# A change to a kernel

A Trainium2 kernel in raw Bass. Each change is traced through the code before it is run; then its result is given, and at the end why.

## The inputs

From the reference program:

~~~python
D_MODEL = 1024
BATCH = 1
SEQ = 128
DEPTH = 2
DEC_BATCH = 1
DEC_SEQ = 256
PAST_LEN = 128
GRID_W = 64
CHUNK = 128
Q_BLOCK = 128
EPS = 1e-6
ALPHA = (2 * DEPTH) ** 0.25
BETA = (8 * DEPTH) ** -0.25
W_A = D_MODEL // 2
DK_A = 64
DV_A = 64
H_A = W_A // DV_A
HD_B = 64
H_B = (D_MODEL // 2) // HD_B
KV_B = H_B // 4
ROPE_THETA = 10000.0
D_INNER = 2 * D_MODEL
HD_C = 64
H_C = D_INNER // HD_C
NG_C = 4
HPG_C = H_C // NG_C
D_STATE = 128
CONV_W = 3
CONV_CH = D_INNER + 2 * NG_C * D_STATE
D_FF = 2816
N_EXPERTS = 8
TOP_K = 2
D_FF_E = 1408
MIX_SIZES = (W_A, W_A, W_A, W_A, 4 * H_A, H_B * HD_B, KV_B * HD_B, KV_B * HD_B)
SSD_SIZES = (D_INNER, CONV_CH, 2 * H_C)
kernel_name = 'hybrid_mlstm_gqa_ssd_moe_diffusion_step'
~~~

The reference program's inputs, by name, type and shape:

~~~text
x_prompt: float32 [1, 128, 1024]
x_sample: float32 [1, 256, 1024]
cache_k_l0: float32 [1, 128, 2, 64]
cache_v_l0: float32 [1, 128, 2, 64]
state_mlstm_c_l0: float32 [1, 2, 8, 64, 64]
state_mlstm_n_l0: float32 [1, 2, 8, 64]
state_mlstm_m_l0: float32 [1, 2, 8]
state_ssd_l1: float32 [1, 2, 32, 64, 128]
c: float32 [1, 1024]
c_ctx: float32 [1024]
ada_w_l0: float32 [1024, 6144]
ada_b_l0: float32 [6144]
mix_w_in_l0: float32 [1024, 2848]
mlstm_gate_b_l0: float32 [4, 8]
mlstm_norm_g_l0: float32 [512]
q_norm_g_l0: float32 [64]
k_norm_g_l0: float32 [64]
mix_w_out_l0: float32 [1024, 1024]
ln1_g_l0: float32 [1024]
ln1_b_l0: float32 [1024]
ln2_g_l0: float32 [1024]
ln2_b_l0: float32 [1024]
ffn_w1_l0: float32 [1024, 2816]
ffn_w3_l0: float32 [1024, 2816]
ffn_w2_l0: float32 [2816, 1024]
ada_w_l1: float32 [1024, 6144]
ada_b_l1: float32 [6144]
ssd_w_in_l1: float32 [1024, 5184]
ssd_conv_w_l1: float32 [3, 3072]
ssd_conv_b_l1: float32 [3072]
ssd_dt_bias_l1: float32 [2, 32]
ssd_a_log_l1: float32 [2, 32]
ssd_d_l1: float32 [32]
ssd_norm_g_l1: float32 [2048]
ssd_w_out_l1: float32 [2048, 1024]
ln1_g_l1: float32 [1024]
ln1_b_l1: float32 [1024]
ln2_g_l1: float32 [1024]
ln2_b_l1: float32 [1024]
router_w_l1: float32 [1024, 8]
router_b_l1: float32 [8]
moe_w1_l1: float32 [8, 1024, 1408]
moe_w3_l1: float32 [8, 1024, 1408]
moe_w2_l1: float32 [8, 1408, 1024]
~~~

## The kernel

This version passes the check below. Parts that the changes do not touch are left out, as marked.

~~~python
from contextlib import ExitStack
import numpy as np
import concourse.bass as bass
from concourse import mybir
F32 = mybir.dt.float32
BF16 = mybir.dt.bfloat16
F32R = mybir.dt.float32r
I32 = mybir.dt.int32
ALU = mybir.AluOpType
ACT = mybir.ActivationFunctionType
X = mybir.AxisListType.X
P = 128
D = 1024
KB = D // P
TP, TS = 128, 256
T = TP + TS
C = T // P
# ... lines 18 to 20 left out
HA = 8
VA = HD + 1
H_ATT, KV = 8, 2
HC, NG, HPG, NS = 32, 4, 8, 128
FF, FE, NE = 2816, 1408, 8
FFB, FEB = FF // P, FE // P
XBCB = 24
SCALE = HD ** -0.5
# ... lines 29 to 34 stand in the diff
TOKN = 2304
ITEMS = 13
OVER = ITEMS - NE
QA, KA, VAT, KM, VM, OM = 0, 512, 640, 768, 1280, 1792
CI = {}
# ... lines 40 to 46 stand in the diff
PV = {}
# ... lines 48 to 64 left out
def ds(start, size):
    return bass.ds(start, size)
def wide(ap, axis, n):
    u = ap.unsqueeze(axis)
    shape = list(u.shape)
    shape[axis] = n
    return u.broadcast_to(shape)
def build(nc, i, o):
    ctx = ExitStack()
    with ctx:
        def sb(name, shape, dt=F32):
            return ctx.enter_context(nc.sbuf_tensor(name, shape, dt))
# ... lines 77 to 84 left out
        arena = placed("arena", [P, 12 * SLOT])
# ... lines 86 to 89 left out
        xT = sb("xT", [P, KB, T])
        uT = placed("uT", [P, KB, T])
        zT = placed("zT", [P, KB, T])
        sqT = placed("sqT", [P, KB, T])
        uT_r, sqT_r = rounded_blocks("uT"), rounded_blocks("sqT")
# ... lines 95 to 100 left out
        ps = ctx.enter_context(nc.psum_tensor("ps", [P, 8, 512], F32))
        ident = cons[:, CI["ident"][0]:CI["ident"][1]]
        def con(name, rows=P):
            return cons[0:rows, CI[name][0]:CI[name][1]]
        def pv(name, j):
            return pvec[:, PV[name][0] + j:PV[name][0] + j + 1]
        def mod(layer, which, b, grp):
            c = layer * 96 + (which * KB + b) * 2 + grp
            return mods[:, c:c + 1]
        def slot(s):
            return arena[:, s * SLOT:(s + 1) * SLOT]
        def slot_r(s):
            return ring_r[:, s * SLOT:(s + 1) * SLOT]
        class Region:
            def __init__(self, ap, at=0):
                self.ap, self.at, self.end = ap, at, ap.shape[1]
            def take(self, n, rows=P):
                assert self.at + n <= self.end, (self.at, n, self.end)
                self.at += n
                return self.ap[0:rows, self.at - n:self.at]
        class Rounded:
            def __init__(self, name, at):
                self.name, self.at = name, at
            def take(self, n):
                self.at += n
                return rounded(self.name, self.at - n, n)
# ... lines 127 to 145 left out
        sa.at = 0
        pexp = sa.take(2 * 896).rearrange("p (b n) -> p b n", b=2)
        pexpT = sa.take(2 * 896).rearrange("p (b n) -> p b n", b=2)
        sa.at = 0
        kw = sa.take(4 * 512).rearrange("p (u h d) -> p u h d", u=4, h=HA)
        sa.at = 0
# ... lines 152 to 158 left out
        gates32 = ga.take(T, 32)
# ... lines 160 to 172 left out
        gbias = sm.take(1, 32)
# ... lines 174 to 180 left out
        cols = sm.take(4 * 6 * HA).rearrange("p (q u h) -> p q u h", q=4, u=6)
# ... lines 182 to 193 left out
        stdr = sb("stdr", [P, T])
# ... lines 195 to 201 left out
        fh.at = 2 * D
# ... lines 203 to 215 left out
        xdt_end, wb.at = wb.at, xdt_at
# ... lines 217 to 220 left out
        wb.at = xdt_end
# ... lines 222 to 225 left out
        yacc = wb.take(C * 512).rearrange("p (c n) -> p c n", c=C)
# ... lines 227 to 243 left out
        rb = Region(sqT[:, :, :].rearrange("p a b -> p (a b)"))
        rdt, rda, rcum = (rb.take(2 * T, HC).rearrange("p (e t) -> p e t", e=2) for _ in range(3))
# ... lines 246 to 279 stand in the diff
        cnt = rt.take(NE)
        cmp1, cmp2 = (rt.take(C * NE * NE) for _ in range(2))
        have, order = rt.take(16), rt.take(16)
        hot = rt.take(OVER * 16)
        pp2, gg2 = (rt.take(C * 16) for _ in range(2))
# ... lines 285 to 298 stand in the diff
# ... lines 299 to 305 left out
        class Serial:
# ... lines 307 to 312 left out
            def done(self, ins, sem, count):
                ins.then_inc(sem, 1)
                self.eng.wait_ge(sem, count)
            def ready(self, ins, sem, count):
# ... lines 317 to 320 left out
        def _(sp):
# ... lines 322 to 328 left out
            def stream(name):
# ... lines 330 to 337 left out
                if loops:
                    with sp.Fori(0, loops) as it:
                        for j in range(RING):
                            sem, count = tile_done(first + j)
                            sp.wait_ge(sem, it * (RING * per) + count)
                            load(name, width, head + j, it * RING + head + j)
                for t in range(head + loops * RING, n):
                    sp.wait_ge(*tile_done(first + t - RING))
                    load(name, width, t, t)
            for name, *_ in STAGES:
                stream(name)
# ... lines 349 to 365 stand in the diff
            with sp.If(n_items > NE):
# ... lines 367 to 373 stand in the diff
                sp.wait_ge(S("x_ready"), 3 * KB + (half + 1) * KB // 2)
                sp.dma_start(o["yT"][:, b], xT[:, b, :]).then_inc(S("stored"), 16)
            sp.wait_ge(S("stored"), 32)
            sp.wait_ge(S("ctx_stored"), 16 * 4)
            sp.wait_ge(S("ssd_stored"), 16 * NG)
        @block.gpsimd
        def _(gp):
            step = Serial(gp, S("pool_step"))
            def ada_tile(layer, n, b):
                src = i[f"w_adav{layer}"]
                gp.dma_start(adaw[layer][b], src[n] if isinstance(n, int) else
                             src[ds(n, 1)].rearrange("a p n -> (a p) n")).then_inc(S(f"ada_in{b}"), 16)
            def ada_tiles(layer, n):
                base = (0, ADA_DVE)[layer]
                with gp.Fori(0, n // 2 - 1) as it:
                    for b in range(2):
                        gp.wait_ge(S("ada_used"), it * 2 + (base + b + 1))
                        ada_tile(layer, it * 2 + (b + 2), b)
# ... lines 392 to 397 stand in the diff
            gp.dma_start(cst[:, 0, :, :, :], i["c0n0"]).then_inc(S("misc_in"), 16)
            gp.dma_start(mrow, i["m0"]).then_inc(S("misc_in"), 16)
            gp.dma_start(qkg, i["qk_g"].partition_broadcast(P)).then_inc(S("misc_in"), 16)
            gp.dma_start(normg, i["mlstm_g"].partition_broadcast(P)).then_inc(S("misc_in"), 16)
            ada_tiles(0, ADA_DVE)
            def scale_x(n):
                gp.wait_ge(S("u_ready"), KB * (n + 1))
                step.done(nc.gpsimd.tensor_scalar_mul(xT[:, :, :], xT[:, :, :], ALPHA), S("ax_ready"), n + 1)
            scale_x(0)
# ... lines 407 to 412 stand in the diff
            gp.dma_start(o["new_cn"], cnew).then_inc(S("ctx_stored"), 16)
            gp.wait_ge(S("z_ready"), 1)
            gp.dma_start(crow[1], i["cond"].partition_broadcast(P)).then_inc(S("cond_in"), 16)
            gp.wait_ge(S("x_ready"), KB)
# ... lines 417 to 428 left out
            for g in range(NG):
# ... lines 430 to 449 left out
                if g:
                    gp.wait_ge(S("yn_ready"), g)
                for c in range(C):
                    step.done(nc.gpsimd.tensor_tensor(heads(yacc[:, c, :]), heads(xg[:, g, c, :]),
                                                      wide(dskip[:, hs], 2, HD), ALU.mult),
                              S("yd_ready"), C * g + c + 1)
# ... lines 456 to 463 stand in the diff
            def layer_norm(ln):
                for q in range(4):
                    act.wait_ge(S("dev_ready"), 4 * ln + q + 1)
# ... lines 467 to 472 stand in the diff
                    nc.scalar.activation(xT[:, b, :], zT[:, b, :], ACT.Identity,
                                         bias=pv("ln", (2 * ln + 1) * KB + b),
                                         scale=pv("ln", 2 * ln * KB + b)).then_inc(S("x_ready"), 1)
# ... lines 476 to 478 left out
# ... lines 479 to 486 stand in the diff
# ... lines 487 to 490 left out
            act.sem_inc(S("tok_free"), 2)
# ... lines 492 to 556 left out
            def ffn_split(it, n):
                g = FIRST["up"] + n
                act.wait_ge(ready[g % RING], it * 16 + 16 * (g // RING + 1))
                width = 2048 if n < FFB and not (isinstance(it, int) and it * RING + n >= FFB) else SLOT
                nc.scalar.activation(fwhi[n % 2][:, 0:width], slot(g % RING)[:, 0:width], ACT.Copy) \
                    .then_inc(S("ffw_hi"), 1)
# ... lines 563 to 630 left out
            for g in range(NG):
# ... lines 632 to 641 left out
                for c in range(C):
# ... lines 643 to 661 stand in the diff
# ... lines 662 to 669 left out
# ... lines 670 to 698 stand in the diff
                        act.wait_ge(S("mh_ready"), it * 4 + (f - 1))
                    nc.scalar.activation(sige[:, f % 2, :], ps[:, 2 * (f % 2), 0:FE // 4], ACT.Silu) \
                        .then_inc(S("msilu_ready"), 1)
                def hidden_hi(n):
                    f0, f1 = 4 * n, min(4 * n + 4, FEB)
                    act.wait_ge(S("mhT_mm"), it * 3 + (n + 1))
                    nc.scalar.activation(heT[:, f0:f1, :],
                                         ps[:, 4 + n, 0:(f1 - f0) * P].rearrange("p (f s) -> p f s", s=P),
# ... lines 707 to 714 stand in the diff
                silu(1)
                split(it, 5)
                split(it, 6)
                silu(2)
                split(it, 7)
                split(it, 8)
                hidden_hi(0)
                silu(3)
                split(it, 9)
                hidden_hi(1)
                hidden_hi(2)
                split(it, 10)
# ... lines 727 to 737 stand in the diff
            layer_norm(3)
        @block.vector
        def _(v):
# ... lines 741 to 753 left out
            def ada_loop(n0, n1):
                at = step.n
# ... lines 756 to 764 left out
            def modulations(layer, b0, b1, count):
                for lo, hi, src in ((b0, 2 * ADA_PE, ps[:, 5, :]), (2 * ADA_PE, b1, mods)) \
                        if layer == 0 and b0 == 0 else ((b0, b1, mods),):
                    c0, c1 = layer * 96 + 2 * lo, layer * 96 + 2 * hi
                    bias = pvec[:, PV[f"adab{layer}"][0] + lo:PV[f"adab{layer}"][0] + hi]
# ... lines 770 to 777 left out
            def modulate(layer, half, n, after=None):
                for b in range(KB):
                    if n:
                        v.wait_ge(S("x_ready"), KB * n + b + 1 - (KB if n else 0))
                    for _, t0, t1 in GROUPS:
                        grp = 0 if t0 == 0 else 1
                        u = V.tensor_scalar(uT[:, b, t0:t1], xT[:, b, t0:t1], mod(layer, 3 * half + 1, b, grp),
                                            mod(layer, 3 * half, b, grp), ALU.mult, ALU.add)
                        if grp == 0:
                            step(u)
# ... lines 788 to 799 stand in the diff
                            step(z)
                    step.done(z, S("z_ready"), KB * ln + b + 1)
                    if after:
                        after(b)
                norm_steps(ln)
            def norm_steps(ln):
                v.wait_ge(S("mean_mm"), ln + 1)
                for q in range(4):
                    step.done(V.tensor_tensor(zT[:, 2 * q:2 * q + 2, :], zT[:, 2 * q:2 * q + 2, :],
                                              wide(ps[:, 6, 0:T], 1, 2), ALU.subtract),
                              S("dev_ready"), 4 * ln + q + 1)
                v.wait_ge(S("std_ready"), ln + 1)
                step(V.reciprocal(stdr[:, :], stdr[:, :]))
                for q in range(4):
                    step.done(V.tensor_tensor(zT[:, 2 * q:2 * q + 2, :], zT[:, 2 * q:2 * q + 2, :],
                                              wide(stdr[:, :], 1, 2), ALU.mult), S("norm_ready"), 4 * ln + q + 1)
# ... lines 816 to 1015 left out
            def ffn_split(it, n):
                g = FIRST["up"] + n
                v.wait_ge(S("ffw_hi"), it * RING + (n + 1))
# ... lines 1019 to 1025 stand in the diff
                    .then_inc(S("u_lo"), 1)
            v.sem_inc(S("h_ready"), 2)
# ... lines 1028 to 1041 left out
            at = step.n
# ... lines 1043 to 1054 left out
            def after(b):
# ... lines 1056 to 1058 left out
                if b < 5:
                    for _ in range((3, 3, 3, 3, 4)[b]):
                        ada1_block(0, 6, done)
# ... lines 1062 to 1068 stand in the diff
            step(V.tensor_scalar_mul(acoef, acoef, -1.0))
# ... lines 1070 to 1154 left out
            for g in range(NG):
# ... lines 1156 to 1166 left out
                v.wait_ge(S("cb_ready"), g + 1)
# ... lines 1168 to 1178 stand in the diff
                        e, c = n // 2, 1 + n % 2
# ... lines 1180 to 1182 left out
                        step.done(V.tensor_tensor(yacc[:, c, :], yacc[:, c, :], inter1, ALU.add),
# ... lines 1184 to 1198 stand in the diff
            v.wait_ge(S("route_mm"), 1)
# ... lines 1200 to 1221 left out
            v.wait_ge(S("route_mm"), 2)
            step(V.tensor_scalar_add(ppos, ps[:, 1, 0:C * NE].rearrange("p (c e) -> p c e", c=C), 1.0))
            step(V.tensor_tensor(ppos, ppos, sel, ALU.mult))
# ... lines 1225 to 1230 stand in the diff
                step(V.tensor_copy(pp2.rearrange("p (c n) -> p c n", c=C)[:, :, NE * j:NE * j + NE], ppos))
# ... lines 1232 to 1237 left out
            step(V.tensor_tensor(hot2, wide(order, 1, OVER), wide(con("irow"), 2, 16), ALU.is_equal))
# ... lines 1239 to 1243 left out
            step(V.tensor_tensor(big2, hot2, wide(con("erow"), 1, OVER), ALU.mult))
            step(V.tensor_reduce(eover, big2, X, ALU.add))
            step(V.tensor_copy(listf[:, NE:ITEMS], eover))
            step(V.tensor_copy(listf[:, 0:NE], con("erow")[:, 0:NE]))
            step(V.memset(listf[:, ITEMS + 2:16], 0.0))
            for src, dst in ((pp2, posi), (gg2, gatei)):
                for c in range(C):
                    step(V.tensor_tensor(big2, hot2, wide(src[:, 16 * c:16 * c + 16], 1, OVER), ALU.mult))
# ... lines 1252 to 1278 stand in the diff
                    V.tensor_tensor(he[:, f * (FE // 4):(f + 1) * (FE // 4)], ps[:, 2 * (f % 2) + 1, 0:FE // 4],
                                    sige[:, f % 2, :], ALU.mult).then_inc(S("mh_ready"), 1)
                def hidden_lo(n):
                    f0, f1 = 4 * n, min(4 * n + 4, FEB)
                    v.wait_ge(S("mhT_hi"), it * 3 + (n + 1))
# ... lines 1284 to 1292 stand in the diff
                split(it, 7)
                hidden(2)
# ... lines 1295 to 1326 stand in the diff
                step.done(z, S("z_ready"), KB * 3 + b + 1)
            norm_steps(3)
        @block.tensor
        def _(pe):
            M = nc.tensor
            def ada(bank, name, t0, n, c0):
                first = FIRST[name] + t0
                with pe.Fori(0, n // RING) as it:
                    for j in range(RING):
                        g = first + j
                        pe.wait_ge(ready[g % RING], it * 16 + 16 * (g // RING + 1))
# ... lines 1338 to 1344 left out
            def layer_norm(ln, between=None):
                for b in range(KB):
                    pe.wait_ge(S("z_ready"), KB * ln + b + 1)
                    m = M.matmul(ps[:, 6, 0:T], onesm[:, :], zT[:, b, :], start=b == 0, stop=b == KB - 1)
                m.then_inc(S("mean_mm"), 1)
                if between:
                    between()
                for b in range(KB):
                    pe.wait_ge(S("sq_ready"), 4 * ln + b // 2 + 1)
                    m = M.matmul(ps[:, 7, 0:T], onesm[:, :], sqT[:, b, :], start=b == 0, stop=b == KB - 1)
                m.then_inc(S("var_mm"), 1)
# ... lines 1356 to 1641 left out
# ... lines 1642 to 1655 stand in the diff
# ... lines 1656 to 1694 left out
            for g in range(NG):
                gate_cols(g)
# ... lines 1697 to 1703 stand in the diff
# ... lines 1704 to 1736 left out
            for c in range(C):
# ... lines 1738 to 1743 left out
                if c == 1:
# ... lines 1745 to 1749 left out
                    for c0 in range(C):
                        m = M.matmul(ps[:, 1, C * NE:(C + 1) * NE], onesf[:, :], sel[:, c0, :],
# ... lines 1752 to 1769 stand in the diff
                                     stop=last and n == 2)
                    return m
                def up(s):
                    f, n = s // 2, s % 2
                    pe.wait_ge(S("split_lo"), it * MOE_TILES + (s + 1))
# ... lines 1775 to 1784 left out
                def turn_h(n, need):
                    pe.wait_ge(S("mh_ready"), it * 4 + need)
# ... lines 1787 to 1805 stand in the diff
                    for f in range(FEB):
                        if n == 0 and f % 4 == 0:
                            pe.wait_ge(S("mhT_lo"), it * 3 + (f // 4 + 1))
                        w = slice(f * 256, (f + 1) * 256)
# ... lines 1810 to 1824 stand in the diff
# ... lines 1825 to 1828 left out
def constants():
    c = np.zeros((P, NCONST), np.float32)
    def put(name, a):
        c[0:a.shape[0], CI[name][0]:CI[name][0] + a.shape[1]] = a
# ... lines 1833 to 1849 left out
    put("pm", ((np.arange(HA) // 2)[:, None] == np.arange(4)[None, :]).astype(np.float32))
# ... lines 1851 to 1856 stand in the diff
# ... lines 1857 to 1921 left out
~~~

## The check

Each version is built for the chip and then run in the instruction-level simulator with its race detector on. The run must end, and the outputs must be finite and agree with the reference within bounds. A version can fail by a data race, a semaphore race, a deadlock, NaN or inf, wrong values, a read of memory that it has not written, or a refusal by the build. The simulator fills memory that was never written with NaN and refuses most reads of bytes that still belong to an earlier tile.

## Change 1, to the kernel above

~~~diff
--- before.py
+++ after.py
@@ -29,6 +29,7 @@
 GROUPS = ((0, 0, TP), (1, TP, T))
 SLOT = 2816
 RING = 4
+MRING = 6
 MOE_TILES = 12
 PAIRS = 3
 TOKW = 288
@@ -40,7 +41,7 @@
 _at = 0
 for _n, _w in (("ident", 128), ("ropec", 128), ("ropes", 128),
                ("iota", 128), ("tri", 128), ("tie", 64), ("selp", 128), ("pm", 4), ("jrow", 16),
-               ("erow", 16), ("irow", OVER)):
+               ("erow", 16), ("irow", OVER), ("tokc", 6), ("dummy", 2)):
     CI[_n] = (_at, _at + _w)
     _at += _w
 NCONST = _at
@@ -246,34 +247,36 @@
         ra.at = 0
         xw = ra.take(4 * 512).rearrange("p (u n) -> p u n", u=4)
         ysq = ra.take(512)
-        utok = sqT_r.rearrange("p a b -> p (a b)").rearrange("p (c n) -> p c n", c=C)
-        rc = Region(zT[:, :, :].rearrange("p a b -> p (a b)"))
-        rcr = Rounded("zT", 0)
-        xe = rcr.take(D).rearrange("p (k s) -> p k s", k=KB)
-        disp = rcr.take(C * P).rearrange("p (c s) -> p c s", c=C)
-        rc.at = rcr.at
-        ye = rc.take(D)
-        comb = rc.take(T)
-        gdisp = stdr[:, :].rearrange("p (c s) -> p c s", c=C)
-        acc = uT
-        rl = Rounded("arena", RING * SLOT)
+        utok = sqT[:, :, :].rearrange("p a b -> p (a b)").rearrange("p (c n) -> p c n", c=C)
+        rs = Region(sqT[:, :, :].rearrange("p a b -> p (a b)"))
+        xrow, ye = rs.take(D), rs.take(D)
+        ytok = utok
+        xe = Rounded("zT", 0).take(D).rearrange("p (k s) -> p k s", k=KB)
+        rc = Region(zT[:, :, :].rearrange("p a b -> p (a b)"), D)
+        disp = rc.take(C * P).rearrange("p (c s) -> p c s", c=C)
+        rl = Rounded("arena", MRING * SLOT)
         whi, wlo = [], []
         for _ in range(PAIRS):
             whi.append(rl.take(SLOT))
             wlo.append(rl.take(SLOT))
-        xelo = rl.take(D).rearrange("p (k s) -> p k s", k=KB)
-        heTlo = rl.take(FEB * P).rearrange("p (f s) -> p f s", f=FEB)
-        utoklo = rl.take(C * D).rearrange("p (c n) -> p c n", c=C)
+        ru_ = Rounded("uT", 0)
+        xelo = ru_.take(D).rearrange("p (k s) -> p k s", k=KB)
+        heTlo = ru_.take(FEB * P).rearrange("p (f s) -> p f s", f=FEB)
         re_ = Region(spare[:, :])
         he = re_.take(FE)
         sige = re_.take(2 * (FE // 4)).rearrange("p (b n) -> p b n", b=2)
         heT = Rounded("spare", re_.at).take(FEB * P).rearrange("p (f s) -> p f s", f=FEB)
         re_.at += FEB * P
         posi = re_.take(C * ITEMS).rearrange("p (c i) -> p c i", c=C)
-        gatei = re_.take(C * ITEMS).rearrange("p (c i) -> p c i", c=C)
+        vals = re_.take(C * 16).rearrange("p (c i) -> p c i", c=C)
+        gatei = vals[:, :, 2:2 + ITEMS]
         listf = re_.take(16)
         routw = re_.take(KB * NE).rearrange("p (k e) -> p k e", k=KB)
         routb = re_.take(NE)
+        found = re_.take(16)
+        rowf = re_.take(1)
+        gslot = re_.take(2)
+        zeros = stdr[:, 2 * P:3 * P]
         rt = Region(spare[:, :])
         logit, sel, ppos, gate, rank, expl = (rt.take(C * NE).rearrange("p (c e) -> p c e", c=C) for _ in range(6))
         vmax, gsum = rt.take(C), rt.take(C)
@@ -285,14 +288,18 @@
         big = rt.take(C * OVER * 16)
         jover, eover = rt.take(OVER), rt.take(OVER)
         lists = sb("lists", [1, 16], I32)
+        rows_in = sb("rows_in", [P, 1], I32)
+        rows_out = sb("rows_out", [P, 1], I32)
+        u_dram = nc.dram_tensor("u_rows", (C * P + P, D), F32, kind="Internal").ap()
+        y_dram = nc.dram_tensor("y_rows", (C * P + P, D), F32, kind="Internal").ap()
         sems = {}
         def S(name):
             if name not in sems:
                 sems[name] = ctx.enter_context(nc.semaphore(name))
             return sems[name]
-        ready = [S(f"slot_ready{s}") for s in range(RING)]
+        ready = [S(f"slot_ready{s}") for s in range(MRING)]
         TILES = FIRST["ssdo"] + 8
-        moe_base = [16 * sum(t % RING == s for t in range(TILES)) for s in range(RING)]
+        moe_base = [16 * sum(s < RING and t % RING == s for t in range(TILES)) for s in range(MRING)]
         def tile_done(t):
             for name, n, _, per in STAGES:
                 if t < FIRST[name] + n:
@@ -349,17 +356,19 @@
                 if name == "ada0a":
                     sp.dma_start(xT[:, :, :], i["xT"]).then_inc(S("x_in"), 16)
             def load_expert(e, s):
-                sp.dma_start(slot(s % RING), i["w_moe"][e, s] if isinstance(e, int) else
-                             i["w_moe"][ds(e, 1), s].rearrange("a p n -> (a p) n")).then_inc(ready[s % RING], 16)
+                sp.dma_start(slot(s % MRING), i["w_moe"][e, s] if isinstance(e, int) else
+                             i["w_moe"][ds(e, 1), s].rearrange("a p n -> (a p) n")).then_inc(ready[s % MRING], 16)
             for s in range(MOE_TILES):
                 if s < RING:
                     sp.wait_ge(*tile_done(max(t for t in range(TILES) if t % RING == s)))
+                elif s < MRING:
+                    sp.wait_ge(S("y_mm"), 3 * KB)
                 else:
-                    sp.wait_ge(S("split_lo"), s - RING + 1)
+                    sp.wait_ge(S("split_lo"), s - MRING + 1)
                 load_expert(0, s)
             with sp.Fori(1, NE) as it:
                 for s in range(MOE_TILES):
-                    sp.wait_ge(S("split_lo"), it * MOE_TILES + (s - RING + 1))
+                    sp.wait_ge(S("split_lo"), it * MOE_TILES + (s - MRING + 1))
                     load_expert(it, s)
             sp.wait_ge(S("routed"), 1)
             n_items = sp.value_load(lists[0:1, ITEMS:ITEMS + 1], min_val=NE, max_val=ITEMS)
@@ -367,7 +376,7 @@
                 with sp.Fori(NE, n_items) as it:
                     e = sp.value_load(lists[0:1, ds(it, 1)], min_val=0, max_val=NE - 1)
                     for s in range(MOE_TILES):
-                        sp.wait_ge(S("split_lo"), it * MOE_TILES + (s - RING + 1))
+                        sp.wait_ge(S("split_lo"), it * MOE_TILES + (s - MRING + 1))
                         load_expert(e, s)
             for half in range(2):
                 b = slice(half * KB // 2, (half + 1) * KB // 2)
@@ -392,6 +401,7 @@
             gp.dma_start(crow[0], i["cond"].partition_broadcast(P)).then_inc(S("cond_in"), 16)
             for b in range(2):
                 ada_tile(0, b, b)
+            step(nc.gpsimd.memset(zeros, 0.0))
             gp.dma_start(gbias, i["gate_b"]).then_inc(S("misc_in"), 16)
             gp.dma_start(kaT[:, P:2 * P], i["cache_kT"]).then_inc(S("misc_in"), 16)
             gp.dma_start(vcache, i["cache_v"]).then_inc(S("misc_in"), 16)
@@ -407,6 +417,11 @@
             gp.wait_ge(S("qk_ready"), 1)
             gp.dma_start(o["new_k"], knew_v).then_inc(S("ctx_stored"), 16)
             gp.dma_start(o["new_v"], tok0[:, 0, VAT:VAT + P]).then_inc(S("ctx_stored"), 16)
+            for c in range(C + 1):
+                gp.dma_start(y_dram[c * P:(c + 1) * P, :].rearrange("p (a b) -> p a b", b=P),
+                             wide(zeros, 1, KB)).then_inc(S("zeroed"), 16)
+            gp.dma_start(u_dram[C * P:(C + 1) * P, :].rearrange("p (a b) -> p a b", b=P),
+                         wide(zeros, 1, KB)).then_inc(S("y_added"), 16)
             gp.wait_ge(S("exp_in"), 1)
             gp.dma_start(o["new_m"], mnew).then_inc(S("ctx_stored"), 16)
             gp.wait_ge(S("state_ready"), 1)
@@ -456,8 +471,32 @@
                 gp.wait_ge(S("snew_half"), 2 * g + 2)
                 gp.dma_start(o["new_ssd"][g], snew).then_inc(S("ssd_stored"), 16)
             scale_x(3)
-            gp.wait_ge(S("utok_mm"), 2 * C)
-            step.done(nc.gpsimd.memset(acc[:, :, :], 0.0), S("macc_ready"), 1)
+            def gather(it):
+                gp.wait_ge(S("rows_in_ready"), it + 1)
+                gp.sem_inc(S("pool_turn"), 1)
+                gp.indirect_dma_start(xrow, None, u_dram, bass.IndirectOffsetOnAxis(ap=rows_in[:, :], axis=0)) \
+                    .then_inc(S("xrow_in"), 16)
+            def scatter(it):
+                gp.wait_ge(S("ye_ready"), it * 2 + 4)
+                gp.wait_ge(S("rows_out_ready"), it * 2 + 2)
+                gp.wait_ge(S("y_added"), it * 16 + 16)
+                gp.sem_inc(S("pool_turn"), 1)
+                gp.indirect_dma_start(y_dram, bass.IndirectOffsetOnAxis(ap=rows_out[:, :], axis=0), ye, None,
+                                      compute_op=ALU.add).then_inc(S("y_added"), 16)
+            gp.wait_ge(S("routed"), 1)
+            n_last = gp.value_load(lists[0:1, ITEMS + 1:ITEMS + 2], min_val=NE - 1, max_val=ITEMS - 1)
+            gp.wait_ge(S("u_stored"), 16 * C)
+            gp.wait_ge(S("zeroed"), 16 * (C + 1))
+            gather(0)
+            with gp.Fori(0, n_last) as it:
+                gp.wait_ge(S("xe_mm"), it * 2 + 2)
+                gather(it + 1)
+                scatter(it)
+            scatter(n_last)
+            gp.wait_ge(S("y_added"), n_last * 16 + 32)
+            gp.sem_inc(S("pool_turn"), 1)
+            for c in range(C):
+                gp.dma_start(ytok[:, c, :], y_dram[c * P:(c + 1) * P, :]).then_inc(S("zeroed"), 16)
         @block.scalar
         def _(act):
             step = Serial(act, S("act_step"))
@@ -467,6 +506,9 @@
                     nc.scalar.activation(sqT[:, 2 * q:2 * q + 2, :], zT[:, 2 * q:2 * q + 2, :], ACT.Square) \
                         .then_inc(S("sq_ready"), 1)
                 act.wait_ge(S("var_mm"), ln + 1)
+                if ln == 0:
+                    act.wait_ge(S("zeroed"), 16 * (C + 1))
+                    act.wait_ge(S("y_added"), 16)
                 nc.scalar.activation(stdr[:, :], ps[:, 7, 0:T], ACT.Sqrt, bias=epsc).then_inc(S("std_ready"), 1)
                 for b in range(KB):
                     act.wait_ge(S("norm_ready"), 4 * ln + b // 2 + 1)
@@ -479,8 +521,7 @@
             nc.scalar.activation(crow[0], crow[0], ACT.Silu).then_inc(S("cond_ready"), 1)
             act.wait_ge(S("gate_mm"), 1)
             act.wait_ge(S("misc_in"), 16 * 7)
-            step.done(nc.scalar.activation(gates32, ps[0:32, 2, 0:T], ACT.Identity, bias=gbias),
-                      S("gates_ready"), 1)
+            step(nc.scalar.activation(gates32, ps[0:32, 2, 0:T], ACT.Identity, bias=gbias))
             for q in range(4):
                 act.dma_start((gli, glf)[q % 2][:, q // 2, :], gates32[HA * q:HA * q + HA, :]) \
                     .then_inc(S("gates_moved"), 16)
@@ -643,19 +684,19 @@
                     nc.scalar.activation(zg[:, g % 2, c, :], ps[:, 5 + c, :], ACT.Silu).then_inc(S("zg_ready"), 1)
                 act.wait_ge(S("cb_mm"), g + 1)
                 if g:
-                    act.wait_ge(S("s_w_ready"), 2 * HPG * g)
+                    act.wait_ge(S("pt_ready"), 2 * HA + 2 * HPG * g)
                 nc.scalar.activation(cb, ps[:, 3, 0:T], ACT.Copy).then_inc(S("cb_ready"), 1)
                 for r in range(HPG):
                     h = g * HPG + r
                     for e in range(2):
-                        act.wait_ge(S("s_bc_mm"), 2 * h + e + 1)
+                        act.wait_ge(S("bc_mm"), 2 * HA + 2 * h + e + 1)
                         if h:
-                            act.wait_ge(S("s_w_ready"), 2 * (h - 1) + e + 1)
+                            act.wait_ge(S("pt_ready"), 2 * HA + 2 * (h - 1) + e + 1)
                         for c in range(C):
                             k = nc.scalar.activation(edec[:, e, c * P:(c + 1) * P],
                                                      ps[:, 3 + e, c * P:(c + 1) * P], ACT.Exp,
                                                      bias=ncumc[:, 3 * e + c, h:h + 1])
-                        k.then_inc(S("s_e_ready"), 1)
+                        k.then_inc(S("e_ready"), 1)
                     if r in (2, 4):
                         e = r // 2 - 1
                         act.wait_ge(S("out_mm"), 2 * g + e + 1)
@@ -670,29 +711,34 @@
             step.done(nc.scalar.activation(gsd, gss, ACT.Sqrt, bias=epsc, scale=1.0 / 512), S("yg_std"), NG)
             layer_norm(2)
             def split(it, s):
-                act.wait_ge(ready[s % RING], it * (16 * MOE_TILES // RING) + (moe_base[s % RING] + 16 * (s // RING + 1)))
+                act.wait_ge(ready[s % MRING],
+                            it * (16 * MOE_TILES // MRING) + (moe_base[s % MRING] + 16 * (s // MRING + 1)))
                 if s >= PAIRS or not isinstance(it, int):
                     act.wait_ge(S("w_used"), it * MOE_TILES + (s - PAIRS + 1))
-                nc.scalar.activation(whi[s % PAIRS], slot(s % RING), ACT.Copy) \
+                nc.scalar.activation(whi[s % PAIRS], slot(s % MRING), ACT.Copy) \
                     .then_inc(S("split_hi"), 1)
+            act.wait_ge(S("y_mm"), 3 * KB)
             for s in range(PAIRS):
                 split(0, s)
             act.wait_ge(S("ssd_stored"), 16 * NG)
             act.wait_ge(S("sel_ready"), 2)
             step.done(nc.scalar.activation(expl, expl, ACT.Exp), S("expl_ready"), 1)
-            for n in range(3):
+            for c in range(C):
                 for half in range(2):
-                    act.wait_ge(S("utok_mm"), 2 * n + half + 1)
-                    nc.scalar.activation(utok[:, n, half * 512:(half + 1) * 512],
-                                         ps[:, 2 + half + 2 * n, :], ACT.Copy).then_inc(S("utok_act"), 1)
+                    act.wait_ge(S("utok_mm"), 2 * c + half + 1)
+                    nc.scalar.activation(utok[:, c, half * 512:(half + 1) * 512],
+                                         ps[:, 2 + half + 2 * c, :], ACT.Copy).then_inc(S("utok_act"), 1)
+                act.wait_ge(S("utok_act"), 2 * c + 2)
+                act.dma_start(u_dram[c * P:(c + 1) * P, :], utok[:, c, :]).then_inc(S("u_stored"), 16)
             act.wait_ge(S("routed"), 1)
             n_last = act.value_load(lists[0:1, ITEMS + 1:ITEMS + 2], min_val=NE - 1, max_val=ITEMS - 1)
-            def item(it, last):
+            def expert_in(it):
                 for n in range(2):
                     act.wait_ge(S("xe_mm"), it * 2 + (n + 1))
                     nc.scalar.activation(xe[:, 4 * n:4 * n + 4, :],
-                                         ps[:, 4 + n, :].rearrange("p (k s) -> p k s", k=4), ACT.Copy) \
+                                         ps[:, 5 + n, :].rearrange("p (k s) -> p k s", k=4), ACT.Copy) \
                         .then_inc(S("xe_hi"), 1)
+            def item(it, last):
                 def silu(f):
                     act.wait_ge(S("w_used"), it * MOE_TILES + (2 * f + 1))
                     if f >= 2:
@@ -707,8 +753,10 @@
                                          ACT.Copy).then_inc(S("mhT_hi"), 1)
                 def out(n):
                     act.wait_ge(S("w_used"), it * MOE_TILES + (8 + 2 * n + 2))
-                    nc.scalar.activation(ye[:, n * 512:(n + 1) * 512], ps[:, (7, 4)[n], :], ACT.Copy) \
-                        .then_inc(S("ye_ready"), 1)
+                    if n == 0:
+                        act.wait_ge(S("rows_out_ready"), it * 2 + 2)
+                    nc.scalar.activation(ye[:, n * 512:(n + 1) * 512], ps[:, (7, 4)[n], :], ACT.Identity,
+                                         scale=gslot[:, 1:2]).then_inc(S("ye_ready"), 1)
                 silu(0)
                 split(it, 3)
                 split(it, 4)
@@ -727,11 +775,14 @@
                 split(it, 11)
                 out(0)
                 if not last:
+                    expert_in(it + 1)
                     split(it, MOE_TILES)
                     split(it, MOE_TILES + 1)
                 out(1)
                 if not last:
                     split(it, MOE_TILES + 2)
+            act.sem_inc(S("ye_ready"), 2)
+            expert_in(0)
             with act.Fori(0, n_last) as it:
                 item(it, False)
             item(n_last, True)
@@ -788,12 +839,12 @@
                     step.done(u, S("u_ready"), KB * n + b + 1)
                     if after:
                         after(b)
-            def layer_norm(layer, half, ln, bank, after=None):
+            def layer_norm(layer, half, ln, src, after=None):
                 v.wait_ge(S("ax_ready"), ln + 1)
                 for b in range(KB):
                     v.wait_ge(S("y_mm"), KB * ln + b + 1)
                     for grp, t0, t1 in GROUPS:
-                        z = V.scalar_tensor_tensor(zT[:, b, t0:t1], ps[:, bank(b), t0:t1],
+                        z = V.scalar_tensor_tensor(zT[:, b, t0:t1], src(b)[:, t0:t1],
                                                    mod(layer, 3 * half + 2, b, grp), xT[:, b, t0:t1],
                                                    ALU.mult, ALU.add)
                         if grp == 0:
@@ -1019,7 +1070,7 @@
                 width = 2048 if n < FFB and not (isinstance(it, int) and it * RING + n >= FFB) else SLOT
                 V.tensor_tensor(slot_r(g % RING)[:, 0:width], slot(g % RING)[:, 0:width],
                                 fwhi[n % 2][:, 0:width].bitcast(F32), ALU.subtract).then_inc(S("ffw_lo"), 1)
-            layer_norm(0, 0, 0, lambda b: b % 4, lambda b: ffn_split(0, b - 4) if b in (4, 5) else None)
+            layer_norm(0, 0, 0, lambda b: ps[:, b % 4, 0:T], lambda b: ffn_split(0, b - 4) if b in (4, 5) else None)
             def u_low(b):
                 v.wait_ge(S("u_hi"), b + 1)
                 V.tensor_tensor(uT_r[:, b, :], uT[:, b, :], sqT_r[:, b, :].bitcast(F32), ALU.subtract) \
@@ -1062,7 +1113,7 @@
                         done += 1
                 if b == 5:
                     modulations(1, 0, 6 * KB, 3)
-            layer_norm(0, 1, 1, lambda b: b % 4, after)
+            layer_norm(0, 1, 1, lambda b: ps[:, b % 4, 0:T], after)
             assert done == 2 * ADA
             modulate(1, 0, 2)
             v.wait_ge(S("soft_log"), 2)
@@ -1168,11 +1219,11 @@
                 for r in range(HPG):
                     h = g * HPG + r
                     for e in range(2):
-                        v.wait_ge(S("s_e_ready"), 2 * h + e + 1)
+                        v.wait_ge(S("e_ready"), 2 * HA + 2 * h + e + 1)
                         if h >= 2:
                             v.wait_ge(S("ysum_mm"), h - 1)
                         step.done(V.tensor_tensor(wdec[:, r % 2, e, :], edec[:, e, :], cb, ALU.mult),
-                                  S("s_w_ready"), 2 * h + e + 1)
+                                  S("pt_ready"), 2 * HA + 2 * h + e + 1)
                     if r == 0:
                         v.wait_ge(S("yd_ready"), C * (g + 1))
                     for n in {3: (0,), 6: (1,), 7: (2, 3)}.get(r, ()):
@@ -1184,15 +1235,14 @@
                                   S("inter_ready"), 4 * g + n + 1)
                 v.wait_ge(S("ysum_mm"), HPG * (g + 1))
                 for c in range(C):
-                    step.done(V.tensor_tensor(yacc[:, c, :], ps[:, c, :], yacc[:, c, :], ALU.add),
-                              S("ybank_ready"), C * g + c + 1)
+                    step(V.tensor_tensor(yacc[:, c, :], ps[:, c, :], yacc[:, c, :], ALU.add))
             close_group(NG - 1)
             group_out(NG - 1)
-            layer_norm(1, 0, 2, lambda b: b % 4)
+            layer_norm(1, 0, 2, lambda b: ps[:, b % 4, 0:T])
             modulate(1, 1, 3)
             def split(it, s):
                 v.wait_ge(S("split_hi"), it * MOE_TILES + (s + 1))
-                V.tensor_tensor(wlo[s % PAIRS], slot(s % RING), whi[s % PAIRS].bitcast(F32), ALU.subtract) \
+                V.tensor_tensor(wlo[s % PAIRS], slot(s % MRING), whi[s % PAIRS].bitcast(F32), ALU.subtract) \
                     .then_inc(S("split_lo"), 1)
             split(0, 0)
             v.wait_ge(S("ssd_stored"), 16 * NG)
@@ -1225,6 +1275,8 @@
             step(V.tensor_scalar_add(ppos, ppos, -1.0))
             step(V.tensor_copy(cnt, ps[:, 1, C * NE:(C + 1) * NE]))
             step(V.tensor_copy(posi[:, :, 0:NE], ppos))
+            step(V.tensor_copy(vals[:, :, 0:2], con("tokc").rearrange("p (c n) -> p c n", c=C)))
+            step(V.memset(vals[:, :, 15:16], 0.0))
             step(V.tensor_copy(gatei[:, :, 0:NE], gate))
             for j in range(2):
                 step(V.tensor_scalar(have[:, NE * j:NE * j + NE], cnt, float(P * (j + 1)), None, ALU.is_gt))
@@ -1252,27 +1304,29 @@
                     step(V.tensor_reduce(dst[:, c, NE:ITEMS], big2, X, ALU.add))
             step(V.tensor_tensor(posi[:, :, NE:ITEMS], posi[:, :, NE:ITEMS], wide(jover, 1, C), ALU.subtract))
             step.done(V.tensor_copy(lists[:, :], listf[0:1, :]), S("routed"), 1)
-            for n in range(3):
-                for half in range(2):
-                    part = slice(half * 512, (half + 1) * 512)
-                    v.wait_ge(S("utok_act"), 2 * n + half + 1)
-                    V.tensor_tensor(utoklo[:, n, part], ps[:, 2 + half + 2 * n, :],
-                                    utok[:, n, part].bitcast(F32), ALU.subtract).then_inc(S("utok_dve"), 1)
             n_last = v.value_load(lists[0:1, ITEMS + 1:ITEMS + 2], min_val=NE - 1, max_val=ITEMS - 1)
             def places(it):
                 for c in range(C):
                     V.tensor_scalar(disp[:, c, :], con("iota"), posi[:, c, ds(it, 1)], None,
                                     ALU.is_equal).then_inc(S("disp_ready"), 1)
-                for c in range(C):
-                    V.tensor_scalar(gdisp[:, c, :], con("iota"), posi[:, c, ds(it, 1)], gatei[:, c, ds(it, 1)],
-                                    ALU.is_equal, ALU.mult).then_inc(S("disp_ready"), 1)
-            def item(it, last):
+            def slot_rows(it):
+                v.wait_ge(S("route_mm"), it + 3)
+                V.tensor_copy(found, ps[:, 7, 384:400]).then_inc(S("rows_step"), 1)
+                v.wait_ge(S("rows_step"), it * 3 + 1)
+                V.tensor_copy(gslot[:, 0:1], found[:, ds(it + 2, 1)]).then_inc(S("rows_step"), 1)
+                V.scalar_tensor_tensor(rowf, found[:, 1:2], con("dummy")[:, 1:2], found[:, 0:1], ALU.mult, ALU.add) \
+                    .then_inc(S("rows_step"), 1)
+                v.wait_ge(S("rows_step"), it * 3 + 3)
+                V.tensor_scalar(rows_in[:, :], rowf, con("dummy")[:, 0:1], None, ALU.add) \
+                    .then_inc(S("rows_in_ready"), 1)
+            def expert_in_lo(it):
                 for n in range(2):
                     v.wait_ge(S("xe_hi"), it * 2 + (n + 1))
                     V.tensor_tensor(xelo[:, 4 * n:4 * n + 4, :],
-                                    ps[:, 4 + n, :].rearrange("p (k s) -> p k s", k=4),
+                                    ps[:, 5 + n, :].rearrange("p (k s) -> p k s", k=4),
                                     xe[:, 4 * n:4 * n + 4, :].bitcast(F32),
                                     ALU.subtract).then_inc(S("xe_lo"), 1)
+            def item(it, last):
                 def hidden(f):
                     v.wait_ge(S("msilu_ready"), it * 4 + (f + 1))
                     v.wait_ge(S("w_used"), it * MOE_TILES + (2 * f + 2))
@@ -1284,9 +1338,19 @@
                     V.tensor_tensor(heTlo[:, f0:f1, :],
                                     ps[:, 4 + n, 0:(f1 - f0) * P].rearrange("p (f s) -> p f s", s=P),
                                     heT[:, f0:f1, :].bitcast(F32), ALU.subtract).then_inc(S("mhT_lo"), 1)
+                if not last:
+                    places(it + 1)
                 split(it, 3)
                 hidden(0)
                 split(it, 4)
+                v.wait_ge(S("y_added"), it * 16 + 16)
+                v.wait_ge(S("xrow_in"), it * 16 + 16)
+                v.wait_ge(S("rows_step"), it * 3 + 3)
+                V.tensor_copy(rows_out[:, :], rows_in[:, :]).then_inc(S("rows_out_ready"), 1)
+                V.tensor_copy(gslot[:, 1:2], gslot[:, 0:1]).then_inc(S("rows_out_ready"), 1)
+                if not last:
+                    v.wait_ge(S("rows_out_ready"), it * 2 + 2)
+                    slot_rows(it + 1)
                 split(it, 5)
                 hidden(1)
                 split(it, 6)
@@ -1295,32 +1359,32 @@
                 split(it, 8)
                 hidden_lo(0)
                 hidden(3)
-                v.wait_ge(S("comb_mm"), it + 1)
-                V.tensor_copy(comb, ps[:, 7, 0:T]).then_inc(S("comb_ready"), 1)
                 hidden_lo(1)
                 hidden_lo(2)
                 split(it, 9)
                 split(it, 10)
                 split(it, 11)
                 if not last:
-                    places(it + 1)
+                    expert_in_lo(it + 1)
                     split(it, MOE_TILES)
                     split(it, MOE_TILES + 1)
-                for b in range(KB):
-                    v.wait_ge(S("madd_mm"), it * KB + (b + 1))
-                    V.tensor_tensor(acc[:, b, :], ps[:, (6, 0, 1, 2)[b % 4], 0:T], acc[:, b, :], ALU.add) \
-                        .then_inc(S("macc_ready"), 1)
-                if not last:
                     split(it, MOE_TILES + 2)
-                v.wait_ge(S("macc_ready"), it * KB + (KB + 1))
             places(0)
+            slot_rows(0)
+            expert_in_lo(0)
             with v.Fori(0, n_last) as it:
                 item(it, False)
             item(n_last, True)
+            def moe_out(b, t0, t1):
+                half, cols = b // 4, slice((b % 4) * P, (b % 4 + 1) * P)
+                return ps[:, C * half + t0 // P:C * half + t1 // P, cols]
             v.wait_ge(S("ax_ready"), 4)
             for b in range(KB):
+                v.wait_ge(S("y_mm"), 3 * KB + 4 * (b // 4) + 4)
                 for grp, t0, t1 in GROUPS:
-                    z = V.scalar_tensor_tensor(zT[:, b, t0:t1], acc[:, b, t0:t1], mod(1, 5, b, grp), xT[:, b, t0:t1],
+                    z = V.scalar_tensor_tensor(zT[:, b, t0:t1].rearrange("p (c t) -> p c t", t=P),
+                                               moe_out(b, t0, t1), mod(1, 5, b, grp),
+                                               xT[:, b, t0:t1].rearrange("p (c t) -> p c t", t=P),
                                                ALU.mult, ALU.add)
                     if grp == 0:
                         step(z)
@@ -1642,14 +1706,14 @@
             def decay_rows(h):
                 for e in range(2):
                     if h:
-                        pe.wait_ge(S("s_e_ready"), 2 * (h - 1) + e + 1)
+                        pe.wait_ge(S("e_ready"), 2 * HA + 2 * (h - 1) + e + 1)
                     M.matmul(ps[:, 3 + e, 0:T], ident[0:HC, h:h + 1].broadcast_to([HC, P]), rcum[:, e, :],
                              start=True, stop=False)
                     M.matmul(ps[:, 3 + e, 0:T], identb16[:, :], wide(maskb16[:, e, :], 1, C),
-                             start=False, stop=True).then_inc(S("s_bc_mm"), 1)
+                             start=False, stop=True).then_inc(S("bc_mm"), 1)
             def head_sums(g, r):
                 h = g * HPG + r
-                pe.wait_ge(S("s_w_ready"), 2 * h + 2)
+                pe.wait_ge(S("pt_ready"), 2 * HA + 2 * h + 2)
                 if r == 0:
                     pe.wait_ge(S("xdt_ready"), 2 * g + 2)
                     if g:
@@ -1697,7 +1761,7 @@
                 if g:
                     turn_y(g - 1)
                 if g:
-                    pe.wait_ge(S("s_e_ready"), 2 * HPG * g)
+                    pe.wait_ge(S("e_ready"), 2 * HA + 2 * HPG * g)
                 for c in range(C):
                     t = slice(c * P, (c + 1) * P)
                     pe.wait_ge(S("bcT_ready"), 8)
@@ -1752,18 +1816,21 @@
                                      start=c0 == 0, stop=c0 == C - 1)
                     m.then_inc(S("route_mm"), 1)
             pe.wait_ge(S("routed"), 1)
-            pe.wait_ge(S("utok_dve"), 6)
+            pe.wait_ge(S("utok_act"), 6)
             n_last = pe.value_load(lists[0:1, ITEMS + 1:ITEMS + 2], min_val=NE - 1, max_val=ITEMS - 1)
+            def find_rows(it):
+                pe.wait_ge(S("disp_ready"), it * C + C)
+                for c in range(C):
+                    m = M.matmul(ps[:, 7, 384:400], disp[:, c, :], vals[:, c, :], start=c == 0, stop=c == C - 1)
+                m.then_inc(S("route_mm"), 1)
+            def expert_in(it):
+                pe.wait_ge(S("xrow_in"), it * 16 + 16)
+                for n in range(2):
+                    for k in range(4):
+                        c0 = (4 * n + k) * P
+                        m = M.transpose(ps[:, 5 + n, k * P:(k + 1) * P], xrow[:, c0:c0 + P], ident)
+                    m.then_inc(S("xe_mm"), 1)
             def item(it, last):
-                pe.wait_ge(S("disp_ready"), it * (2 * C) + C)
-                for b in range(KB):
-                    for c in range(C):
-                        for n, u in enumerate((utok, utoklo)):
-                            m = M.matmul(ps[:, 4 + b // 4, (b % 4) * P:(b % 4 + 1) * P],
-                                         u[:, c, b * P:(b + 1) * P], disp[:, c, :],
-                                         start=c == 0 and n == 0, stop=c == C - 1 and n == 1)
-                    if b % 4 == 3:
-                        m.then_inc(S("xe_mm"), 1)
                 def three(out, xh, xl, wh, wl, first, last):
                     for n, (a, b) in enumerate(((xh, wh), (xh, wl), (xl, wh))):
                         m = M.matmul(out, a, b, start=first and n == 0,
@@ -1787,19 +1854,19 @@
                     for f in range(4 * n, min(4 * n + 4, FEB)):
                         m = M.transpose(ps[:, 4 + n, (f % 4) * P:(f % 4 + 1) * P], he[:, f * P:(f + 1) * P], ident)
                     m.then_inc(S("mhT_mm"), 1)
-                pe.wait_ge(S("macc_ready"), it * KB + 1)
                 for s in range(6):
                     up(s)
+                    if s == 1:
+                        pe.wait_ge(S("ye_ready"), it * 2 + 2)
+                        if not last:
+                            find_rows(it + 1)
                 turn_h(0, 2)
                 up(6)
                 up(7)
                 turn_h(1, 3)
-                pe.wait_ge(S("disp_ready"), it * (2 * C) + 2 * C)
-                for c in range(C):
-                    m = M.transpose(ps[:, 7, c * P:(c + 1) * P], gdisp[:, c, :], ident)
-                m.then_inc(S("comb_mm"), 1)
                 turn_h(2, 4)
-                pe.wait_ge(S("comb_ready"), it + 1)
+                if not last:
+                    pe.wait_ge(S("rows_in_ready"), it + 2)
                 for n in range(4):
                     s = 8 + n
                     pe.wait_ge(S("split_lo"), it * MOE_TILES + (s + 1))
@@ -1810,15 +1877,22 @@
                         m = three(ps[:, (7, 4)[n // 2], (n % 2) * 256:(n % 2 + 1) * 256], heT[:, f, :],
                                   heTlo[:, f, :], whi[s % PAIRS][:, w], wlo[s % PAIRS][:, w], f == 0, f == FEB - 1)
                     m.then_inc(S("w_used"), 1)
-                for b in range(KB):
-                    pe.wait_ge(S("ye_ready"), it * 2 + (1 + b // 4))
-                    if b >= 4:
-                        pe.wait_ge(S("macc_ready"), it * KB + (b - 2))
-                    M.matmul(ps[:, (6, 0, 1, 2)[b % 4], 0:T], ye[:, b * P:(b + 1) * P], comb,
-                             start=True, stop=True).then_inc(S("madd_mm"), 1)
+                    if n == 1 and not last:
+                        expert_in(it + 1)
+            find_rows(0)
+            pe.wait_ge(S("rows_in_ready"), 1)
+            expert_in(0)
             with pe.Fori(0, n_last) as it:
                 item(it, False)
             item(n_last, True)
+            pe.wait_ge(S("zeroed"), 16 * (2 * C + 1))
+            pe.wait_ge(S("ye_ready"), n_last * 2 + 4)
+            for half in range(2):
+                for c in range(C):
+                    for j in range(4):
+                        b = 4 * half + j
+                        m = M.transpose(ps[:, C * half + c, j * P:(j + 1) * P], ytok[:, c, b * P:(b + 1) * P], ident)
+                m.then_inc(S("y_mm"), 4)
             layer_norm(3)
 def blocks(w, n):
     w = np.asarray(w)
@@ -1851,6 +1925,8 @@
     put("jrow", np.broadcast_to(np.repeat(np.float32([1, 2]), NE), (P, 16)))
     put("erow", np.broadcast_to(np.tile(np.arange(NE, dtype=np.float32), 2), (P, 16)))
     put("irow", np.broadcast_to(np.arange(OVER, dtype=np.float32), (P, OVER)))
+    put("tokc", np.stack([np.float32(x) for n in range(C) for x in (n * P + a, np.ones(P))], 1))
+    put("dummy", np.stack([np.float32(C * P + a), -np.float32(C * P + a)], 1))
     return c
 def kernel(**inputs):
     from concourse import bacc
~~~

### Trace

1. Hunks in order.
   - `MRING = 6`; new constants `tokc` (6 columns) and `dummy` (2).
   - The layout moves: `xrow`/`ye`/`ytok` in sqT, `disp` in zT from column D, `xelo`/`heTlo` in uT, weight pairs at arena slots 6 to 11, `vals`/`found`/`rowf`/`gslot` in spare, `zeros` in stdr.
   - New I32 `rows_in`/`rows_out` and DRAM `u_rows`/`y_rows`. Six ready semaphores.
   - SP loads use six slots. Pool zeroes DRAM, then gathers and scatter-adds per item.
   - ACT waits for the zeroing in layer norm 0. `gates_ready` goes, and `s_e_ready`, `s_bc_mm`, `s_w_ready` merge into `e_ready`, `bc_mm`, `pt_ready`.
   - ACT stores utok to DRAM, copies xe from banks 5 and 6, and scales ye by `gslot`.
   - DVE loses utoklo, comb, acc and `ybank_ready`, and gains `slot_rows`, the `rows_out` copies and `moe_out`.
   - PE gains `find_rows`, `expert_in` and a final transpose of `ytok`, and loses the combine matmuls.

2. Arena. 6·SLOT plus 2·PAIRS·SLOT is 12·SLOT, and the arena is `[P, 12 * SLOT]`, so it fits exactly. In uT, 1024 + 11·128 = 2432, below 3072. In sqT, xrow is 0:1024 and ye 1024:2048. In zT, xe is 0:1024 and disp 1024:1408. Spare grows by 9 + 16 + 1 + 2 = 28 columns; its total is not printed.

3. Weight ring counts. Each slot takes two tiles per item, so 16·12//6 = 32. Tile 0 waits base + 16, tile 6 base + 32, and tile 12 (next item's first) base + 48 = 32 + base + 16, which agrees. Slots 4 and 5 have base 0 by `s < RING and`. Load s = 6 waits `split_lo` 1; in item 1, s = 0 waits 12 − 6 + 1 = 7, which is tile 6, the last user of slot 0. Loads 4 and 5 wait `y_mm` 24, the end of the ssdo matmuls. Which SSD buffers lie in those slots is left out. ACT's wait for `ssd_stored` follows its first splits, as before, so whether snew lies there cannot be settled from the print.

4. Zeroing. Pool's `step(memset(zeros))` waits for completion before any DMA reads it. Four y DMAs bring `zeroed` to 64 and the dummy-row DMA brings `y_added` to 16. ACT waits for 64 and 16 before the first printed overwrite of stdr. Could that deadlock? Pool reaches the DMAs after `qk_ready`, in the mixer that feeds layer norm 0; no printed wait runs back from that norm.

5. First gather. ACT copies utok, waits `utok_act` 2c + 2, then stores the chunk. Pool waits `u_stored` 48 before overwriting xrow, so the store has finished reading sqT. It does not wait for the dummy rows of u_rows directly, but ACT waited `y_added` 16 before issuing any u store, which gives the order. The offset is 384 + a − (384 + a)·found1 + found0: a token row when found1 is 1, otherwise 384 + a, at most 511 of 512 rows. Rows within one scatter are therefore distinct, as the Trainium skill's DMA page requires of accumulating scatters.

6. Row search. `places(0)` raises `disp_ready` to 3, and `find_rows(0)` waits 3. `route_mm` had two increments, so the third satisfies `slot_rows(0)`'s wait for 3. `vals` holds index, one, 13 gates and a zeroed column 15, all written before `routed`. `found[:, it + 2]` is therefore the gate of that item. `disp` is rewritten for it + 1 only after DVE waited `route_mm` it + 3, so the earlier matmul has read it.

7. Same-engine DVE hazards. The Trainium skill's vector page says the drain does not make read-after-write safe. `found` is waited for by `rows_step` 3it + 1, and `rowf` by 3it + 3. `rows_in` has no `rows_step`; its copy waits `xrow_in` 16it + 16, and that gather waited `rows_in_ready` it + 1, so the write is complete. Before the next `slot_rows`, `rows_out_ready` 2it + 2 covers reads of `rows_in` and `gslot[:, 0:1]`; 3it + 3 covers reads of `found`; the gather covers rowf's reader.

8. Reuse of ye, `rows_out` and `gslot[:, 1:2]`. In item it DVE waits `y_added` 16it + 16, which means scatter it − 1 finished. That scatter waited `ye_ready` 2it + 2, so ACT finished both reads of the old gate. ACT's `out(0)` waits `rows_out_ready` 2it + 2, so it cannot overwrite ye under the old scatter. With n_last = 7, the last scatter leaves `y_added` at 16 + 8·16 = 144, and Pool waits 7·16 + 32 = 144.

9. Does the pipeline cycle? Pool runs gather 0, gather 1, scatter 0, gather 2. DVE item 0 makes `rows_in` 1 from `find_rows(1)`, which PE issues after `up(1)`; DVE reaches it after splits 3 and 4, while `up(1)` needs only earlier splits. Item 1 DVE needs scatter 0, which needs gather 1 issued and `ye_ready` 4; ACT's `out(1)` of item 0 comes before its item 1. ACT's `expert_in(it + 1)` waits for transposes issued after n == 1, whose splits 8 and 9 come earlier. PE's n = 2 and 3 need splits 10 and 11, which precede `expert_in_lo`. No cycle; last items skip the matching pairs on all engines.

10. PSUM banks. The Trainium skill's PSUM page forbids two engines on one bank and quadrant at once.
   - Bank 7: PE writes rows after `ye_ready` 2it + 2, and writes the output only after `rows_in_ready` it + 2, when DVE's read is over.
   - Banks 5 and 6: transposes for it + 1 follow `mhT_lo` 3it + 3 in n == 0. ACT reads, then DVE after `xe_hi`. The next `turn_h(1)` relies on an `xe_lo` wait in `up`, left out.
   - Banks 0 to 3: `macc_ready` is gone, but `turn_h(2, 4)` waits `mh_ready` for all four chunks before the next item.
   - Bank 4: the next `turn_h(0)` follows the `ye_ready` wait at s == 1.

11. xe, xelo and heT. xe is rewritten after `xe_mm` of it + 1, issued behind all six-plus `up` matmuls of item it; matmuls complete in order. xelo waits `xe_hi`, so it is later still. heT is rewritten after the next `mhT_mm`, behind the output matmuls.

12. End. `ytok` loads raise `zeroed` from 64 to 112 = 16·7, which PE waits for. `ye_ready` ends at 2 + 2(n_last + 1) = 2n_last + 4. Half 0 goes to banks 0 to 2 and half 1 to 3 to 5; `moe_out` reads bank 3·half + t//P, columns (b % 4)·P, the same placement. `y_mm` reaches 28, then 32; DVE waits for 28 and 32. The Trainium skill's main page gives compute semaphores an increment of 1, while this matmul adds 4; the Bass builder's view of a larger step is not printed, a small build risk. Layer norm 3 uses banks 6 and 7, and its squares overwrite sqT only after the transposes.

13. Merged semaphores. The offset 2·HA = 16 needs 16 mLSTM increments each, by the same engines; those lines are left out. Printed SSD waits all carry the offset consistently. No printed wait names `gates_ready`, `ybank_ready`, `macc_ready` or `comb_mm` any more. Ten names go and ten come, `pool_turn` and `rows_step` among them.

14. Weighing. No printed line yields a fault. Remaining risk sits in unseen SSD placement, the spare size, the count of 16 and the increment of 4. The riskiest new access is the scatter-add from ye with `rows_out`, closed by `gp.wait_ge(S("y_added"), it * 16 + 16)` and DVE's equal wait before rewriting the rows. The forecast is a pass.

Verdict before the run: it passes the check (chance of passing: 77 in 100).

### Result

The version passed the check. It also gave the right result on a Trainium2 chip.

## Why change 1 passed

A near version failed with a data race:

~~~text
PsumBankConflict: PSUM bank conflict (core 0): DVE READ(ps) and the earlier PE WRITE(ps) both use PSUM bank 0, partitions 0-31, and nothing orders them: the earlier instruction is PE instruction #7261 and engine DVE is only synchronized with PE instructions through #7260.
Prior Instruction I-9528 :  PE Matmult out=[dt.float32@ps_set+384:[[4096, 128], [1, 128]]] in=[dt.float32@cons_set:[[881, 128], [1, 128]], dt.float32@sqT_set+128:[[3072, 128], [1, 128]]] start_tensor_calc=True stop_tensor_calc=True is_transpose=True tile_size=(128, 128) tile_position=(0, 0) 
[cut]
~~~

From that version to this one (the hunks that bear on the fault; 7 others are left out):

~~~diff
--- before.py
+++ after.py
@@ -291,5 +291,4 @@
         rows_in = sb("rows_in", [P, 1], I32)
         rows_out = sb("rows_out", [P, 1], I32)
-        psf = ps[:, :, :].rearrange("p a b -> p (a b)")
         u_dram = nc.dram_tensor("u_rows", (C * P + P, D), F32, kind="Internal").ap()
         y_dram = nc.dram_tensor("y_rows", (C * P + P, D), F32, kind="Internal").ap()
@@ -1376,5 +1376,19 @@
                 item(it, False)
             item(n_last, True)
-            layer_norm(1, 1, 3, lambda b: psf[:, b * T:(b + 1) * T])
+            def moe_out(b, t0, t1):
+                half, cols = b // 4, slice((b % 4) * P, (b % 4 + 1) * P)
+                return ps[:, C * half + t0 // P:C * half + t1 // P, cols]
+            v.wait_ge(S("ax_ready"), 4)
+            for b in range(KB):
+                v.wait_ge(S("y_mm"), 3 * KB + 4 * (b // 4) + 4)
+                for grp, t0, t1 in GROUPS:
+                    z = V.scalar_tensor_tensor(zT[:, b, t0:t1].rearrange("p (c t) -> p c t", t=P),
+                                               moe_out(b, t0, t1), mod(1, 5, b, grp),
+                                               xT[:, b, t0:t1].rearrange("p (c t) -> p c t", t=P),
+                                               ALU.mult, ALU.add)
+                    if grp == 0:
+                        step(z)
+                step.done(z, S("z_ready"), KB * 3 + b + 1)
+            norm_steps(3)
         @block.tensor
         def _(pe):
@@ -1870,10 +1887,11 @@
             item(n_last, True)
             pe.wait_ge(S("zeroed"), 16 * (2 * C + 1))
-            pe.wait_ge(S("ye_ready"), n_last * 2 + 2)
-            for b in range(KB):
+            pe.wait_ge(S("ye_ready"), n_last * 2 + 4)
+            for half in range(2):
                 for c in range(C):
-                    q = b * C + c
-                    m = M.transpose(psf[:, q * P:(q + 1) * P], ytok[:, c, b * P:(b + 1) * P], ident)
-                m.then_inc(S("y_mm"), 1)
+                    for j in range(4):
+                        b = 4 * half + j
+                        m = M.transpose(ps[:, C * half + c, j * P:(j + 1) * P], ytok[:, c, b * P:(b + 1) * P], ident)
+                m.then_inc(S("y_mm"), 4)
             layer_norm(3)
 def blocks(w, n):
~~~

The easiest place to break was the last read-out, where DVE reads PSUM while PE is still transposing.

The near version packed its tiles densely: `q = b * C + c`, written at `psf[:, q * P:(q + 1) * P]`. A bank holds four of these tiles, so bank 0 took all of b = 0 and also b = 1, c = 0. Yet `y_mm` rose by 1 after each b, so DVE could read b = 0 while PE still wrote q = 3.

The message shows exactly this. The PE write is a transpose to `ps_set+384` from `sqT_set+128`, which is b = 1, c = 0. It is instruction #7261, while DVE is synchronized only through #7260.

This version puts one half and one c in each bank, `ps[:, C * half + c, j * P:(j + 1) * P]`, and raises `y_mm` only after a half, with `m.then_inc(S("y_mm"), 4)`. DVE waits `3 * KB + 4 * (b // 4) + 4`, that is 28 and then 32. Banks 0 to 2 are finished at 28, and PE then writes banks 3 to 5.

The deciding rule is in the message and in the Trainium skill's PSUM page: order two engines by bank and quadrant, not by address.

The trace in hindsight. The forecast was right. Step 12 decided it: it recounts 28 and 32, the banks 0 to 2 and 3 to 5, and the matching read. It did not raise bank sharing during the hand-over as a question, and step 14 ranked the scatter as riskier. 

The pass settles the open doubts: the spare total, `m.then_inc(S("y_mm"), 4)`, the unseen 16 increments behind `2 * HA`, and, for this run, where snew lies. Steps 2, 3, 10 and 13 rested partly on left-out lines. For step 10, printed lines also cover the next `turn_h(1, 3)`: it waits `mh_ready`, which DVE raises in `hidden` after `expert_in_lo`.

To carry over. When PE results are handed to another engine piece by piece through PSUM, map each piece to its bank and quadrants and check that the count the reader waits for covers every write to that bank in those quadrants, not only to the columns read, except later writes that PE issues only after a wait which shows that the read is over.
